# A change to a kernel

A Trainium2 kernel in raw Bass. Each change is traced through the code before it is run; then its result is given, and at the end why.

## The inputs

From the reference program:

~~~python
D_MODEL = 1024
BATCH = 1
SEQ = 256
DEPTH = 2
D_MIX = D_MODEL
HEAD_DIM = 64
A_HEADS = 6
A_DIM = A_HEADS * HEAD_DIM
IDX_HEADS = 4
IDX_DIM = 64
TOPK_MAX = 256
Q_BLOCK = 128
B_HEADS = 6
B_DK = 64
B_DV = 64
B_DIM = B_HEADS * B_DV
HGRN_CHUNK = 64
C_GROUPS = 4
C_DIM = D_MIX - A_DIM - B_DIM
C_GROUP_DIM = C_DIM // C_GROUPS
C_CHUNK = 128
ROPE_THETA = 10000.0
F_DENSE = 2816
N_EXPERTS = 8
TOP_K = 2
F_EXPERT = 3584
N_DENSE = (DEPTH + 1) // 2
N_MOE = DEPTH // 2
EPS = 1e-6
IN_WIDTHS = (A_DIM, HEAD_DIM, HEAD_DIM, IDX_HEADS * IDX_DIM, IDX_DIM, IDX_HEADS, B_HEADS * B_DK, B_HEADS * B_DK, B_HEADS * B_DV, B_HEADS * B_DV, 2 * C_DIM)
IN_DIM = sum(IN_WIDTHS)
NSA_HEADS = 6
NSA_KV_GROUPS = 2
NSA_REP = NSA_HEADS // NSA_KV_GROUPS
N_BRANCH = 3
CMP_LEN = 32
CMP_STRIDE = 16
CMP_HIDDEN = 2 * HEAD_DIM
SEL_BLOCK = 64
SEL_TOP_N = 16
WINDOW = 512
NSA_Q_BLOCK = 32
MLA_HEADS = 5
MLA_Q_RANK = 256
MLA_KV_RANK = 128
MLA_NOPE_DIM = 64
MLA_ROPE_DIM = 32
MLA_V_DIM = 64
def setup_inputs(seed=0):
    out = dict(first_inputs(seed))
    for name, value in second_inputs(seed + 1).items():
        if name != "x":
            out[name + "_2"] = value
    return out
def setup_inputs(seed=0):
    import zlib
    import numpy as np
    out = dict(_drawn_inputs(seed))
    spreads = {}
    factors = {'hgrn_out_norm': 5.238,
     'gmlp_vnorm_g': 7.005,
     'gmlp_vnorm_b': 5.12,
     'gmlp_b_s': 7.888,
     'ln1_gain_2': 2.981,
     'cmp_pos_k_2': 8.0,
     'cmp_pos_v_2': 11.847,
     'mla_q_norm_2': 8.0,
     'mla_kv_norm_2': 8.0,
     'ret_gn_gain_2': 6.437,
     'ln2_gain_2': 4.414}
    for name, (base, spread) in spreads.items():
        noise = np.random.default_rng([zlib.crc32(name.encode()), seed]).standard_normal(out[name].shape)
        drawn = base * np.exp(spread * noise) if base else spread * noise
        out[name] = __import__('jax').numpy.asarray(drawn.astype(out[name].dtype))
    for name, factor in factors.items():
        out[name] = (out[name] * factor).astype(out[name].dtype)
    return out
~~~

## The kernel

This version passes the check below. Parts that the changes do not touch are left out, as marked.

~~~python
from contextlib import ExitStack
import numpy as np
import concourse.bass as bass
from concourse import mybir
F32 = mybir.dt.float32
I32 = mybir.dt.int32
ALU = mybir.AluOpType
ACT = mybir.ActivationFunctionType
AX = mybir.AxisListType.X
P = 128
S = 256
D = 1024
KD = D // P
DEPTH = 2
HD = 64
EPS = 1e-6
NEG = -1e30
# ... lines 18 to 54 left out
    def rates(theta, dim, heads, at, width=P):
# ... lines 56 to 87 left out
def vector_rows():
    at = [0, 0, 0]
# ... lines 90 to 92 left out
                             (1, "b_ada", 96), (2, "cmp_pos_k_2", 32), (2, "cmp_pos_v_2", 32)):
        VEC[name] = (tile, at[tile])
        VEC_LOADS.append((name, tile, at[tile], rows))
        at[tile] += rows
    for name, rows in (("onorm", 2), ("ret_gain", 6)):
        VEC[name] = (0, at[0])
# ... lines 99 to 105 stand in the diff
DENSE_ADA = [(0, 10), (0, 11)] + [(1, i) for i in range(12)]
LATE_SUMS = range(6, 10)
D_UNITS = (F_DENSE // 256 + 1) // 2
DENSE_ADA_AT = (0, 2, 4, 6, 8, 10, 12, 12, 13, 13, 14, 14, 15, 16)
def d_pairs(u):
    return min(2, F_DENSE // 256 - 2 * u)
# ... lines 112 to 118 left out
def stream_items():
    before = [("ada", 0, i) for i in range(4)]
    experts, after = [], []
    for layer in range(DEPTH):
# ... lines 123 to 130 left out
        if layer == 0:
            for n in range(2 * D_UNITS):
                kind, u = dense_step(n)
                out += [(kind, u), (kind + "room", u)]
                out += [("ada", *DENSE_ADA[i]) for i, step in enumerate(DENSE_ADA_AT) if step == n - 1]
            for n in range(len(ffn_groups(F_DENSE))):
                out.append(("down", n))
                out += [("ada", *DENSE_ADA[i]) for i, step in enumerate(DENSE_ADA_AT) if step == n + 2 * D_UNITS]
# ... lines 139 to 145 left out
    for layer in range(DEPTH):
# ... lines 147 to 157 left out
PLACE = {item: n for n, item in enumerate(BEFORE)}
PLACE.update({item: FIRST_EXPERT + n for n, item in enumerate(EXPERTS)})
PLACE.update({item: FIRST_AFTER + n for n, item in enumerate(AFTER)})
# ... lines 161 to 169 left out
    def at(self, engine, *name):
        if self.known is None:
            return 1
        return self.known[(engine, *name)]
    def now(self, engine):
        return self.last[engine]
def program(nc, given, out, known, stop=None, dumps=None):
    count = Counts(known)
    up, at, now = count.up, count.at, count.now
    with ExitStack() as ctx:
# ... lines 180 to 191 left out
        mods = sb("mods", [P, DEPTH, 48])
        gain = sb("gain", [P, 4, KD])
        lower = sb("lower", [P, DEPTH, 3])
        stat = sb("stat", [P, 128])
        table = sb("table", [P, 4, 2, S])
        SCR = sb("scratch", [P, 13200])
        acc = ctx.enter_context(nc.psum_tensor("acc", [P, 4, 512], F32))
# ... lines 199 to 221 left out
        pe_done, act_done = sem("pe_done"), sem("act_done")
        dve_done, pool_done = sem("dve_done"), sem("pool_done")
# ... lines 224 to 258 left out
        for n, item in enumerate(BEFORE):
            note(n, item)
        before_experts = dict(counts)
        for i, item in enumerate(EXPERTS):
# ... lines 263 to 268 left out
        for i, item in enumerate(AFTER):
# ... lines 270 to 277 left out
        def w_cols(item, width):
            return slot_of(item)[:, 0:KD * width].rearrange("p (k f) -> p k f", k=KD)
        def by_rows(w):
            return w.rearrange("(k p) f -> p k f", p=P)
        g = given
        def loads(item):
            kind = item[0]
            s = slot_of(item)
            if kind == "ada":
                return [(w_cols(item, 512), by_rows(g["w_ada"][item[1]])[:, :, item[2] * 512:item[2] * 512 + 512])]
            if item[0] == "in2" and item[2] == 0:
                w = by_rows(g["w_in_2"][item[1]])
                v = w_cols(item, 512)
# ... lines 291 to 296 stand in the diff
                return [(w_cols(item, b - a), by_rows(w)[:, :, a:b])]
            if kind in ("out1", "out2"):
                w = g["w_out" if kind == "out1" else "w_out_2"][item[1]]
                return [(w_cols(item, 512), by_rows(w)[:, :, item[2] * 512:item[2] * 512 + 512])]
            if kind.endswith("room"):
                return []
            if kind in ("sgate", "srise"):
                n, first = P * d_pairs(item[1]), S * item[1]
                v = s[:, 0:2 * KD * n].rearrange("p (k h c) -> p k h c", k=KD, h=2)
                w = by_rows(g["ffn_w_gate" if kind == "sgate" else "ffn_w_up"][0])
# ... lines 307 to 311 left out
            if kind == "sup":
                v = s.rearrange("p (k h c) -> p k h c", k=KD, h=2)
                w = by_rows(g["w_up_2"][item[1]])
# ... lines 315 to 328 left out
            if kind == "router":
                return [(s[:, 0:64].rearrange("p (k e) -> p k e", k=KD), by_rows(g["moe_w_router"][0]))]
# ... lines 331 to 335 left out
            if kind == "mla":
                l = item[1]
                return [(s[:, 0:960].rearrange("p (k f) -> p k f", k=2), by_rows(g["mla_w_uq_2"][l])),
# ... lines 339 to 347 left out
        for n, item in enumerate(BEFORE):
# ... lines 349 to 353 left out
        for i, item in enumerate(AFTER):
# ... lines 355 to 367 left out
        FIRST = slice(CONST["ident"][0], CONST["ones"][0] + P)
        REST = slice(2 * P, CONSTS.shape[1])
# ... lines 370 to 375 left out
        for l in range(DEPTH):
# ... lines 377 to 384 left out
        def body_sync(sp):
# ... lines 386 to 388 left out
            for n, item in enumerate(BEFORE):
                if stop is not None and n >= stop[0]:
                    break
                if n == 4:
                    for b, name in enumerate(("positions", "positions_2")):
# ... lines 394 to 398 left out
                for place, src in loads(item):
                    sp.dma_start(place, src).then_inc(landed[n % SLOTS], 16)
            if stop is None:
                sources = {"egate": g["moe_w_gate"], "eup": g["moe_w_up"], "edown": g["moe_w_down"]}
                def expert_load(item, n, which):
# ... lines 404 to 411 left out
                    else:
                        ks = SLOT // w
                        sp.dma_start(ring[:, n % SLOTS, :].rearrange("p (k f) -> p k f", k=ks),
                                     by_rows(src)[:, ks * b:ks * b + ks, f:f + w]).then_inc(landed[n % SLOTS], 16)
                for i, item in enumerate(EXPERTS):
# ... lines 417 to 419 left out
                with sp.Fori(1, NE) as e:
                    which = sp.value_load(m_order[0:1, bass.ds(e, 1)], min_val=0, max_val=NE - 1)
                    for i, item in enumerate(EXPERTS):
# ... lines 423 to 430 left out
                for i, item in enumerate(AFTER):
                    n = FIRST_AFTER + i
                    sp.wait_ge(*free_of(n - SLOTS))
                    for place, src in loads(item):
                        sp.dma_start(place, src).then_inc(landed[n % SLOTS], 16)
        accv = acc[:, :, :].rearrange("p b (h t) -> p (b h) t", t=S)
        T0, T1 = slice(0, P), slice(P, S)
# ... lines 438 to 453 left out
        def start_pool(pool):
            pool.wait_ge(dve_done, at("dve", "rows cleared"))
            for place, src in vec_loads:
                pool.dma_start(place, src).then_inc(params_landed, 16)
# ... lines 458 to 505 left out
        def tables_dve(dve):
# ... lines 507 to 509 left out
            for i, (b, rate) in enumerate(((0, "rate64"), (1, "rate64"), (1, "rate16"), (1, "rate32"))):
# ... lines 511 to 515 left out
            for part in TWO_PI_PARTS:
                settle(dve, "dve", dve_done)
                for i in range(4):
                    dve.scalar_tensor_tensor(ang[:, i, :], turns[:, i, :], -float(part), ang[:, i, :], ALU.mult, ALU.add)\
# ... lines 520 to 530 left out
        def ada_vec_pe(pe, i, bank, bank_read):
            item = ("ada", 0, i)
            w = w_cols(item, 512)
# ... lines 534 to 540 left out
            for later in range(2):
                for q in range(4):
                    k = 2 * q + later
                    mm = pe.matmul(acc[32 * q:32 * q + 32, bank, :], weights[:, k, :], w[:, k, :], start=not later, stop=bool(later),
                                   skip_group_check=True)
            mm.then_inc(freed_by_pe, 1)
        def ada_vec_act(act, i, bank):
# ... lines 548 to 550 left out
            act.activation(part_sum[i % 2], acc[:, bank, :], ACT.Copy).then_inc(act_done, up("act", "ada parts", i))
        def ada_sum_pe(pe, i, place, place_read):
# ... lines 553 to 555 left out
            for j in range(4):
                mm = pe.matmul(place[:, j:j + 1], part_sum[i % 2][:, j * P:(j + 1) * P], ones[:, 0:1], start=True, stop=True,
                               skip_group_check=True)
            mm.then_inc(pe_done, up("pe", "ada sum", i))
        def ada_mods_dve(dve, first, last, place):
            dve.wait_ge(pe_done, at("pe", "ada sum", last))
            a, b = 4 * first, 4 * last + 4
            dve.tensor_tensor(mods[:, 0, a:b], place, columns("b_ada", a, b - a), ALU.add).then_inc(dve_done, up("dve", "mods", 0, last))
# ... lines 564 to 566 left out
        def ada_dve(dve, l, i):
            item = ("ada", l, i)
            w = w_cols(item, 512)
# ... lines 570 to 606 left out
        def norm_act(act, tag, x_ready, scale_of, shift_of, place=None, wait_scale=(), between=lambda: None):
            place = hT if place is None else place
# ... lines 609 to 615 left out
            for k in range(KD):
                act.wait_ge(dve_done, at("dve", "scaled", tag, k))
                act.activation(place[:, k, :], hT[:, k, :], ACT.Identity, scale=scale_of(k),
# ... lines 619 to 629 left out
        def keep_busy_pe(pe, n, bank=acc):
            for _ in range(n):
                pe.matmul(bank[:, 0, 0:S], ones, K("slot_ids"), start=True, stop=True)
# ... lines 633 to 639 left out
        def root_act(act, wait, name, place):
            act.wait_ge(dve_done, wait)
            act.activation(place, place, ACT.Sqrt).then_inc(act_done, up("act", *name))
        def inverse_root_dve(dve, name, place):
            dve.wait_ge(act_done, at("act", *name))
            dve.reciprocal(place, place).then_inc(dve_done, up("dve"))
# ... lines 646 to 662 left out
        def joint_norm_act(act, x_ready):
            for k in JOINT_ORDER:
                act.wait_ge(*x_ready(k))
                act.activation(hT[:, k, :], xT[:, k, :], ACT.Square).then_inc(act_done, up("act"))
                act.activation(gained_squares[:, k, :], xT[:, k, :], ACT.Square, scale=column("g_final", k))\
                   .then_inc(act_done, up("act", "squares", JOINT, k))
            act.wait_ge(dve_done, at("dve", "joint spread"))
            act.activation(rstd, rstd, ACT.Sqrt, scale=EPS).then_inc(act_done, up("act", "root", JOINT))
            act.activation(first_spread, first_spread, ACT.Sqrt).then_inc(act_done, up("act", "first root"))
        def joint_norm_pe(pe):
            for k in JOINT_ORDER:
                pe.wait_ge(act_done, at("act", "squares", JOINT, k))
                for bank, squares in ((3, hT), (2, gained_squares)):
                    mm = pe.matmul(wrk[:, bank, 0:S], ones, squares[:, k, :], start=(k == 0), stop=(k == KD - 1))
                    if k == KD - 1:
                        mm.then_inc(pe_done, up("pe", "sum of squares", bank))
# ... lines 679 to 700 left out
        def project_pe(pe, tag, plan, i, bank, bank_read):
            name, item, mode, cols, m, p0, places = plan[i]
# ... lines 703 to 706 left out
            for k in range(KD):
                if i == 0:
                    pe.wait_ge(*h_ready(tag, k))
                if mode == "f":
                    mm = pe.matmul(acc[p0:p0 + m, bank, 0:S], cols(k), hT[:, k, :], start=(k == 0), stop=(k == KD - 1))
                else:
                    t = T0 if mode == "t0" else T1
                    mm = pe.matmul(acc[:, bank, 0:m], hT[:, k, t], cols(k), start=(k == 0), stop=(k == KD - 1))
# ... lines 715 to 718 left out
        def project_pair_pe(pe, tag, entries, bank, bank_read):
            for name, item, mode, cols, m, p0, places in entries:
# ... lines 721 to 723 left out
            for k in range(KD):
                mms = [pe.matmul(acc[p0:p0 + m, bank, 0:S], cols(k), hT[:, k, :], start=(k == 0), stop=(k == KD - 1), skip_group_check=True)
                       for name, item, mode, cols, m, p0, places in entries]
            for mm, entry in zip(mms, entries):
                mm.then_inc(pe_done, up("pe", "proj", tag, entry[0]))
        def project_act(act, tag, plan, i, bank):
            name, item, mode, cols, m, p0, places = plan[i]
            if i + 1 == len(plan) or plan[i + 1][1] != item:
                act.wait_ge(freed_by_pe, freeing(item))
            else:
# ... lines 734 to 741 stand in the diff
            name, tile, turn, tab, p0, rows = entry
            pe.wait_ge(*tile_ready)
            if bank_read:
                pe.wait_ge(*bank_read)
            pe.matmul(acc[p0:p0 + rows, bank, 0:S], K(turn)[p0:p0 + rows, p0:p0 + rows], tile, start=True, stop=True)\
              .then_inc(pe_done, up("pe", "rope", tag, name))
        def rope_tile_dve(dve, tag, i, entry, bank, tile_ready):
# ... lines 749 to 753 left out
            dve.wait_ge(pe_done, at("pe", "rope", tag, name))
            dve.tensor_tensor(b, acc[p0:p0 + rows, bank, 0:S], table[p0:p0 + rows, tab, 1, :], ALU.mult)\
               .then_inc(dve_done, up("dve"))
            settle(dve, "dve", dve_done)
            dve.tensor_tensor(tile, a, b, ALU.add).then_inc(dve_done, up("dve", "rope", tag, name))
        def rope_pe(pe, tag, plan, ready):
            for i, entry in enumerate(plan):
                before = (dve_done, at("dve", "rope", tag, plan[i - 2][0])) if i >= 2 else None
                rope_tile_pe(pe, tag, entry, i % 2, before, (act_done, ready(entry[0])))
        def rope_dve(dve, tag, plan, ready):
            for i, entry in enumerate(plan):
                rope_tile_dve(dve, tag, i, entry, i % 2, (act_done, ready(entry[0])))
        def outproj_first_pe(pe, item, h, ms, ks):
            w = w_cols(item, 512)
# ... lines 768 to 772 left out
        def outproj_more_pe(pe, item, h, ms, ks):
            w = w_cols(item, 512)
# ... lines 775 to 777 left out
        def outproj_last_pe(pe, tag, item, h, ks):
            w = w_cols(item, 512)
# ... lines 780 to 794 left out
        def out_waits(tag, items):
            return [(freed_by_pe, freeing(items[m // 4])) if m % 4 >= 2 else (pe_done, at("pe", "out", tag, m | 1))
                    for m in range(KD)]
        Z = lambda o, *shape: carve(SCR, o, *shape)
# ... lines 799 to 807 left out
        def att_scores_pe(pe, tag, pair, branches):
# ... lines 809 to 813 left out
            for t in range(2):
                for u in pair:
                    b = branches[u]
                    lo, hi = spans(b["kind"])[t]
                    mm = pe.matmul(wrk[:, u % 2, lo:hi], b["q"][:, t * P:(t + 1) * P], b["k"][:, 0:hi - lo], start=True, stop=True)
                    if t:
                        mm.then_inc(pe_done, up("pe", "scores", tag, u))
        def att_turn_pe(pe, tag, u, b):
# ... lines 822 to 824 left out
            if b["kind"] == "cmp":
                for t, (lo, hi) in enumerate(spans("cmp")):
                    mm = pe.transpose(wrk[0:15, 2 + u % 2, t * P:(t + 1) * P], a_prob[tag[0]][u % 2][:, lo:hi], ident)
# ... lines 828 to 852 left out
        def att_pe(pe, tag, branches, beside=lambda u: None, late=()):
# ... lines 854 to 856 left out
            for p, pair in enumerate(pairs):
# ... lines 858 to 865 left out
        def att_dve(dve, tag, branches, beside=lambda u: None):
            def masked(u, b):
# ... lines 868 to 872 left out
                for t, (lo, hi) in enumerate(spans(b["kind"])):
                    dve.tensor_tensor_reduce(out=a_score[tag[0]][u % 2][:, lo:hi], in0=wrk[:, u % 2, lo:hi], in1=b["mask"][:, lo:hi],
                                             scale=b["scale"], scalar=3 * NEG, op0=ALU.add, op1=ALU.max,
# ... lines 876 to 878 left out
            def probs(u, b):
                dve.wait_ge(act_done, at("act", "exp", tag, u))
                if b["kind"] == "cmp":
                    for t, (lo, hi) in enumerate(spans("cmp")):
                        dve.tensor_tensor_reduce(out=a_prob[tag[0]][u % 2][:, lo:hi], in0=a_prob[tag[0]][u % 2][:, lo:hi],
                                                 in1=K("cmp_see")[:, lo:hi], scale=1.0, scalar=0.0, op0=ALU.mult, op1=ALU.add,
# ... lines 885 to 890 left out
                for t, (lo, hi) in enumerate(spans(b["kind"])):
                    if b["gate"] is None:
                        ins = dve.tensor_scalar(a_prob[tag[0]][u % 2][:, lo:hi], a_prob[tag[0]][u % 2][:, lo:hi], a_stat(u, 3)[:, t:t + 1],
                                                None, ALU.mult)
                    else:
                        ins = dve.tensor_scalar(a_prob[tag[0]][u % 2][:, lo:hi], a_prob[tag[0]][u % 2][:, lo:hi], a_stat(u, 3)[:, t:t + 1],
# ... lines 897 to 899 left out
            for u, b in enumerate(branches):
# ... lines 901 to 911 left out
        def head_out(dve, tag, u, b, head):
            dve.wait_ge(pe_done, at("pe", "value", tag, u))
            dve.tensor_copy(b["place"], acc[b["p0"]:b["p0"] + HD, head % 2, 0:S]).then_inc(dve_done, up("dve", "head out", tag, head))
        def att_act(act, tag, branches, beside=lambda u: None):
            def exps(u, b):
# ... lines 917 to 919 left out
                for t, (lo, hi) in enumerate(spans(b["kind"])):
                    act.activation(a_prob[tag[0]][u % 2][:, lo:hi], a_score[tag[0]][u % 2][:, lo:hi], ACT.Exp, bias=a_stat(u, 1)[:, t:t + 1],
# ... lines 922 to 924 left out
            for u, b in enumerate(branches):
# ... lines 926 to 934 left out
                    ins = act.activation(a_probT[tag[0]][u % 2], wrk[:, 2 + u % 2, 0:384], ACT.Copy)
                ins.then_inc(act_done, up("act", "probT", tag, u))
        b_q, b_kk, b_f, b_g = Z(0, 3, S), Z(768, 3, S), Z(1536, 3, S), Z(2304, 3, S)
        b_i, c_u, c_v = Z(3072, 2, 384), Z(3840, 2, S), Z(4352, 2, S)
        s_q, s_k, s_iq, s_ik = Z(4864, 3, S), Z(5632, 1, S), Z(5888, 2, S), Z(6400, 1, S)
        s_v, s_iw = Z(6656, 2, HD), Z(6784, 2, 4)
        s_mask, s_work = Z(6800, 384), Z(7184, 384)
# ... lines 942 to 948 stand in the diff
                return [(tile[HD * p:HD * p + HD, 0, :], ACT.Copy, scale) for p in range(2)]
            plan = [(f"bi{t}", items[4], f"t{t}", cols(4, 0, 384), 384, 0, [(b_i[:, t, :], ACT.Copy, 1.0)]) for t in range(2)]
            plan += [(f"bf{j}", items[3], "f", cols(3, P * j, P), P, 0,
                      [(b_f[:, j, :], ACT.Sigmoid, 1.0), (b_kk[:, j, :], ACT.Sigmoid, -1.0)]) for j in range(3)]
# ... lines 953 to 964 stand in the diff
            tiles = [("iq0", s_iq[:, 0, :]), ("iq1", s_iq[:, 1, :]), ("ik", s_ik[:, 0, :]), ("ak", s_k[:, 0, :])]
            tiles += [(f"aq{j}", s_q[:, j, :]) for j in range(3)]
            return [(name, tile, "turn64", 0, 0, P) for name, tile in tiles]
        def index_pe(pe, l, pair):
            if pair == 0:
                pe.wait_ge(dve_done, at("dve", "rope", ("1", l), "ik"))
                for b in range(2):
# ... lines 972 to 975 left out
            for part in range(2):
                for h in (2 * pair, 2 * pair + 1):
                    p0 = HD * (h % 2)
                    q, k = s_iq[p0:p0 + HD, h // 2, :], s_ik[p0:p0 + HD, 0, :]
                    if part == 0:
# ... lines 981 to 984 left out
        def index_act(act, l, pair):
            for h in (2 * pair, 2 * pair + 1):
# ... lines 987 to 989 left out
                act.activation(s_relu[h % 2], acc[:, h % 2, 0:384], ACT.Relu, scale=IDX_SCALE).then_inc(act_done, up("act", "index", l, h))
        IDX_SCALE = float(HD) ** -0.5
        QT = ((0, P), (P, 384))
        def index_dve(dve, l, pair):
            for h in (2 * pair, 2 * pair + 1):
                dve.wait_ge(act_done, at("act", "index", l, h))
                for t, (lo, hi) in enumerate(QT):
                    if h == 0:
                        ins = dve.tensor_scalar(s_work[:, lo:hi], s_relu[0][:, lo:hi], s_iw[:, t, 0:1], None, ALU.mult)
                    else:
                        ins = dve.scalar_tensor_tensor(s_work[:, lo:hi], s_relu[h % 2][:, lo:hi], s_iw[:, t, h:h + 1],
                                                       s_work[:, lo:hi], ALU.mult, ALU.add)
# ... lines 1002 to 1005 left out
        def topk_rounds_dve(dve, n):
            for _ in range(n):
                settle(dve, "dve", dve_done)
                for t, (lo, hi) in enumerate(QT):
                    dve.max(stat[:, 8 * t:8 * t + 8], s_work[:, lo:hi]).then_inc(dve_done, up("dve"))
                settle(dve, "dve", dve_done)
                for t, (lo, hi) in enumerate(QT):
                    dve.match_replace(s_work[:, lo:hi], stat[:, 8 * t:8 * t + 8], s_work[:, lo:hi], TAKEN)\
# ... lines 1014 to 1019 left out
        def branches1(l):
            out = []
            for h in range(6):
                p0, j = HD * (h % 2), h // 2
                out.append(dict(q=s_q[p0:p0 + HD, j, :], k=s_k[p0:p0 + HD, 0, :], v=lambda t: s_v[:, t, :], mask=s_mask, head=h,
                                kind="causal", scale=float(HD) ** -0.5, gate=None, first=True, last=True, p0=p0,
                                place=mixT[p0:p0 + HD, j, :],
                                ready=[(dve_done, at("dve", "rope", ("1", l), "aq2")), (dve_done, at("dve", "band end", l))] if h == 0 else [],
# ... lines 1028 to 1109 left out
        SCAN = HD // 2
# ... lines 1111 to 1171 left out
        def inter_pe(pe, l, a):
# ... lines 1173 to 1175 left out
            for b in range(1, NB):
                for h in range(2):
                    rows = slice(HD * h, HD * h + HD)
# ... lines 1179 to 1200 left out
        def block_keys_act(act, l, j):
            act.wait_ge(dve_done, at("dve", "w", l, j))
            act.activation(grid(r_kdec)[:, :, C - 1 - j:C - j], grid(r_w[j % 2])[:, :, C - 1:C], ACT.Copy)\
               .then_inc(act_done, up("act", "kdec", l) if j == C - 1 else up("act", "kdec part", l, j))
# ... lines 1205 to 1222 left out
        def weigh_dve(dve, l, j):
            f, q, p = grid(b_f), grid(b_q), grid(r_p)
            n, qw = band(j)
            if j:
                settle(dve, "dve", dve_done)
                if j >= 2:
                    dve.wait_ge(act_done, at("act", "kdec part", l, j - 2))
# ... lines 1230 to 1275 left out
        def states_dve(dve, l, a):
# ... lines 1277 to 1279 left out
            for i in range(HD // SCAN):
                part = r_state[a][:, SCAN * i:SCAN * (i + 1), :].rearrange("p v b -> p (v b)")
                dve.tensor_tensor_scan(part, wide, part, 0.0, ALU.mult, ALU.add)\
# ... lines 1283 to 1288 left out
        def head_norm_dve(dve, l):
# ... lines 1290 to 1298 left out
            for lo, hi in ((0, 2), (2, 3)):
                n = (hi - lo) * S
                dve.tensor_tensor(mixT[:, 3 + lo:3 + hi, :], r_o[:, lo:hi, :], wrk[:, 1 + lo // 2, 0:n].rearrange("p (a t) -> p a t", t=S), ALU.mult)\
                   .then_inc(dve_done, up("dve", "b out", l) if lo else up("dve"))
# ... lines 1303 to 1395 left out
        def d_adas(n):
            return [i for i, step in enumerate(DENSE_ADA_AT) if step == n]
# ... lines 1398 to 1492 left out
        def residual_of(tag):
            return lambda k: (dve_done, at("dve", "residual", tag, k))
        def x_ready(l):
            return residual_of(("ffn", 0)) if l else (lambda k: (act_done, at("act", "x")))
        def act_from(wait_names):
            return lambda name: at("act", "proj", wait_names, name)
# ... lines 1499 to 1506 stand in the diff
        INDEXED_AT = {4: 0, 5: 1}
        ROUNDS_AT = {6: 1, 7: 1, 8: 1, 9: 1, 10: 1, 11: 1, 12: 1, 13: 1}
        FIRST_BESIDE = len(FIRST_STEPS)
        def steps1(l):
            steps = FIRST_STEPS
            for j in range(C):
                steps += BESIDE_BANDS[l].get(j, ())
# ... lines 1514 to 1518 left out
        def bank1_read(l, n, bank):
            users = [i for i in range(n) if bank1(i) == bank]
            return step1_read(l, users[-1]) if users else None
        def step1_read(l, n):
            kind, _, name = steps1(l)[n].partition(" ")
# ... lines 1524 to 1529 left out
            return dve_done, at("dve", "rope", ("1", l), name)
# ... lines 1531 to 1537 left out
        def step1_pe(pe, l, step):
            n = number1(l, step)
            kind, _, name = step.partition(" ")
            bank, bank_read = bank1(n), bank1_read(l, n, bank1(n))
            if kind == "p":
                plan, i = plan1_place(l, name)
                if name == "ik":
                    project_pair_pe(pe, ("1", l), (plan[i], plan[plan1_place(l, "ak")[1]]), bank, bank_read)
                else:
                    project_pe(pe, ("1", l), plan, i, bank, bank_read)
            elif kind == "a":
                ada_vec_pe(pe, int(name), bank, bank_read)
            elif kind == "s":
                ada_sum_pe(pe, int(name), acc[:, bank, 0:4], bank_read)
            else:
                i, entry, ready = rope1_entry(l, name)
                rope_tile_pe(pe, ("1", l), entry, bank, bank_read, ready)
        def step1_act(act, l, step):
            n = number1(l, step)
            kind, _, name = step.partition(" ")
            if kind == "p":
                plan, i = plan1_place(l, name)
                if name == "bg0":
                    act.wait_ge(dve_done, at("dve", "index", l, 3))
                project_act(act, ("1", l), plan, i, bank1(n))
# ... lines 1563 to 1568 stand in the diff
            kind, _, name = step.partition(" ")
            if kind == "r":
                i, entry, ready = rope1_entry(l, name)
                rope_tile_dve(dve, ("1", l), i, entry, bank1(n), ready)
            elif kind == "s":
                ada_mods_dve(dve, int(name), int(name), acc[:, bank1(n), 0:4])
        ATTENDED, RECURRENT = (0, 1, 2, 6, 7), (3, 4, 5)
        head_mods = wrk[:, 2, 0:16]
        def block1_pe(pe, l):
# ... lines 1578 to 1592 left out
            for j in range(C):
# ... lines 1594 to 1596 left out
                for step in BESIDE_BANDS[l].get(j, ()):
# ... lines 1598 to 1609 left out
            items = out_items("out1", l)
            pe.wait_ge(dve_done, at("dve", "o", l))
            outproj_first_pe(pe, items[1], 1, range(0, 2), ATTENDED[3:])
            head_sums_pe(pe, l)
            pe.wait_ge(dve_done, at("dve", "head out", ("1", l), 5))
            outproj_first_pe(pe, items[0], 0, range(2), ATTENDED)
            head_roots_pe(pe, l)
            outproj_first_pe(pe, items[0], 0, range(2, 4), ATTENDED)
            outproj_more_pe(pe, items[1], 1, range(0, 2), ATTENDED[:3])
            outproj_first_pe(pe, items[1], 1, range(2, 4), ATTENDED)
            pe.wait_ge(dve_done, at("dve", "b out", l))
            for h in range(2):
                outproj_last_pe(pe, tag, items[h], h, RECURRENT)
            norm_pe(pe, ("ffn", l))
        def block1_act(act, l):
# ... lines 1625 to 1638 left out
            for j in range(C):
                block_keys_act(act, l, j)
                for step in BESIDE_BANDS[l].get(j, ()):
# ... lines 1642 to 1654 left out
        def block1_dve(dve, l):
# ... lines 1656 to 1668 left out
            for j in range(C):
# ... lines 1670 to 1676 left out
                for step in BESIDE_BANDS[l].get(j, ()):
# ... lines 1678 to 1745 left out
        def tile_columns(g, j):
            if tiles_of(g) == 4:
                return slice(j * P, (j + 1) * P)
            return slice(2 * P * (j // 2) + j % 2, 2 * P * (j // 2) + 2 * P, 2)
# ... lines 1750 to 1797 left out
                dve.tensor_tensor(m_cmp[2 + t], m_cmp[2 + t], K("before").rearrange("p (a b) -> p a b", a=NE), ALU.mult)\
# ... lines 1799 to 1843 left out
        def order_dve(dve):
# ... lines 1845 to 1850 left out
            dve.tensor_tensor(o_same, o_same, K("before").rearrange("p (a b) -> p a b", a=NE), ALU.mult).then_inc(ordered, 1)
# ... lines 1852 to 1857 left out
            for b in range(2):
                place = K("slot_ids")[:, b * (NE // 2):(b + 1) * (NE // 2)].unsqueeze(2).broadcast_to([P, NE // 2, NE])
                here = o_here.rearrange("p (q b) e -> p b q e", b=2)[:, b]
                if b == 0:
                    for q, r in ((0, 0), (2, 1), (1, 2), (3, 3)):
                        ins = dve.tensor_tensor(here[:, q:q + 1], rank[:, 0:1], place[:, r:r + 1], ALU.is_equal)
                    ins.then_inc(ordered, 1)
                else:
                    dve.tensor_tensor(here, rank, place, ALU.is_equal).then_inc(ordered, 1)
            dve.wait_ge(ordered, 7)
            values = [all_routes[:, i, 0:NE] for i in range(4)] + [K("slot_ids")[:, 0:NE], m_true]
            for i, v in enumerate(values):
# ... lines 1870 to 1884 left out
        def experts_any_pe(pe):
# ... lines 1886 to 1891 left out
            def rise(e, g, width):
# ... lines 1893 to 1895 left out
                for j in range(tiles_of(g)):
                    i = first_tile(g) + j
                    pe.wait_ge(ffn_act, e * UP_TILES + (base + i - 3))
                    for kind, lo in (("egate", 0), ("eup", S)):
                        for item in expert_items(kind, g):
                            w = expert_cols(item)
                            for k, at_ in item_ks(item):
                                mm = pe.matmul(wrk[:, j % 4, lo:lo + width], w[:, at_, tile_columns(g, j)], hT[:, k, 0:width],
# ... lines 1904 to 2021 left out
        def rows_at(e, half):
            return slice(half * LIGHT, half * LIGHT + LIGHT)
        def quarter(c):
            return slice(c * THIRTY, c * THIRTY + THIRTY)
# ... lines 2026 to 2045 left out
        def experts_few_pe(pe):
# ... lines 2047 to 2058 left out
            def rise(e, g):
                for kind, lo in (("egate", GATE_AT), ("eup", UP_AT)):
                    banks_read(e, g, kind)
                    for item in expert_items(kind, g):
                        arrive(e, item)
                        w = expert_cols(item)
                        for k, at_ in item_ks(item):
                            for c in range(EXPERT_GROUPS[g][1] // 512):
                                mm = pe.matmul(flat_wrk[:, lo + c * 512:lo + (c + 1) * 512], hT[:, k, 0:P], w[:, at_, c * 512:(c + 1) * 512],
                                               start=(k == 0), stop=(k == KD - 1), skip_group_check=True)
                        mm.then_inc(freed_by_pe, 1)
            def rise_light(e, g):
                n2, n4 = half_width(g), quarter_width(g)
                for kind, lo in (("egate", GATE_AT), ("eup", UP_AT)):
                    banks_read(e, g, kind)
                    for item in expert_items(kind, g):
                        arrive(e, item)
                        w = expert_cols(item)
                        def halves():
                            for k, at_ in item_ks(item):
                                for h in range(2):
                                    mm = pe.matmul(flat_wrk[h * HD:h * HD + HD, lo:lo + n2], hT[:, k, 0:HD], w[:, at_, h * n2:(h + 1) * n2],
                                                   start=(k == 0), stop=(k == KD - 1), skip_group_check=True)
                            return mm
                        def quarters():
                            for k, at_ in item_ks(item):
                                for c in range(4):
                                    mm = pe.matmul(flat_wrk[quarter(c), lo + n2:lo + n2 + n4], hT[:, k, LIGHT:MIDDLE],
# ... lines 2087 to 2098 left out
            def turn_columns(e, g, c):
                if tiles_of(g) == 4:
                    return slice(c * P, (c + 1) * P)
                return slice(2 * P * (c // 2) + c % 2, 2 * P * (c // 2) + 2 * P, 2)
# ... lines 2103 to 2218 left out
        def experts_few_act(act):
# ... lines 2220 to 2229 left out
            def gates(e, g, place, width):
                act.wait_ge(*expert_freed(e, "egate", g))
                act.wait_ge(ffn_act, tile_of(e, first_tile(g)))
                act.activation(place[:, 0:width], flat_wrk[:, GATE_AT:GATE_AT + width], ACT.Silu).then_inc(ffn_silu, tiles_of(g))
# ... lines 2234 to 2252 left out
        def experts_few_dve(dve):
# ... lines 2254 to 2290 left out
            def slices(e):
                for g in range(E_LAST + 1):
# ... lines 2293 to 2296 left out
                    silu, held, _ = held_by(e)
# ... lines 2298 to 2343 left out
        def plan2(l):
            items = [("in2", l, i) for i in range(len(IN2))]
            w = [w_cols(items[i], b - a) for i, (a, b) in enumerate(IN2)]
            def cols(i, c, n):
                return lambda k: w[i][:, k, c:c + n]
            def tile(name, i, c, place, func=ACT.Copy, scale=1.0, m=P, p0=0):
                return (name, items[i], "f", cols(i, c, m), m, p0, [(place[p0:p0 + m], func, scale)])
            def rows(name, i, c, n, place, func=ACT.Copy):
                return [(f"{name}{t}", items[i], f"t{t}", cols(i, c, n), n, 0, [(place[:, t, 0:n], func, 1.0)]) for t in range(2)]
            def heads5(name, i, c, place, func=ACT.Copy, scale=1.0):
                return [tile(name + "0", i, c, place[:, 0, :], func, scale, HD, HD),
                        tile(name + "1", i, c + HD, place[:, 1, :], func, scale),
                        tile(name + "2", i, c + HD + P, place[:, 2, :], func, scale)]
# ... lines 2357 to 2376 left out
        def cmp_blocks(src):
            for g_ in range(2):
                v = src[HD * g_:HD * g_ + HD, 0, :].rearrange("p (c b) -> p b c", b=16)
                for par in range(2):
                    for later in range(2):
                        yield (slice(HD * par, HD * par + HD), slice(8 * later, 8 * later + 8), slice(15 * g_, 15 * g_ + 15),
                               v[:, par:16:2, later:later + 15])
        def key_blocks_act(act, l):
            act.wait_ge(dve_done, at("dve", "rope", ("2", l), "nkc"))
# ... lines 2386 to 2451 left out
        def latent_sums_pe(pe, l, bank, bank_read):
# ... lines 2453 to 2456 left out
            pe.matmul(acc[:, bank, S:2 * S], ones, l_tmp3[:, 2, :], start=True, stop=True).then_inc(pe_done, up("pe", "latent sums", l))
# ... lines 2458 to 2461 left out
        def latent_sums_dve(dve, l, bank):
            dve.wait_ge(pe_done, at("pe", "latent sums", l))
            dve.tensor_scalar(l_tmp[:, 0:S], acc[:, bank, 0:S], 1.0 / 256, EPS, ALU.mult, ALU.add).then_inc(dve_done, up("dve"))
# ... lines 2465 to 2474 left out
        def shared_key_act(act, l):
            act.wait_ge(dve_done, at("dve", "rope", ("2", l), "kpe"))
# ... lines 2477 to 2484 left out
        STEPS = STEPS_FIRST + tuple(step for steps in BESIDE for step in steps)
# ... lines 2486 to 2491 left out
        def step_read(l, n):
            kind, _, name = STEPS[n].partition(" ")
# ... lines 2494 to 2500 left out
        def step_pe(pe, l, n):
            kind, _, name = STEPS[n].partition(" ")
            bank, bank_read = 2 + n % 2, step_read(l, n - 2) if n >= 2 else None
# ... lines 2504 to 2511 left out
            else:
                entries = mla_entries(l)
                _, m, width, parts, place = [entry for entry in entries if entry[0] == name][0]
# ... lines 2515 to 2522 left out
        def step_act(act, l, n):
            kind, _, name = STEPS[n].partition(" ")
# ... lines 2525 to 2527 left out
            elif kind == "m":
                entries = mla_entries(l)
                _, m, width, parts, place = [entry for entry in entries if entry[0] == name][0]
# ... lines 2531 to 2534 left out
                act.activation(place, acc[0:m, 2 + n % 2, 0:width], ACT.Copy).then_inc(act_done, up("act", "mla", l, name))
        def step_dve(dve, l, n):
            kind, _, name = STEPS[n].partition(" ")
# ... lines 2538 to 2545 left out
        def branches2(l):
            out = []
            for i, br, g_ in [(i, br, g_) for i in range(3) for br in range(3) for g_ in range(2)]:
# ... lines 2549 to 2557 left out
                out.append(dict(q=q, k=k, v=v, mask=K("cmp_hide") if br == 0 else K("causal"), kind="cmp" if br == 0 else "causal",
                                scale=float(HD) ** -0.5, gate=lambda t, c=3 * h + br: n_gate[:, t, c:c + 1], first=br == 0,
# ... lines 2560 to 2563 left out
            for h in range(5):
                p0 = HD * (h % 2)
                out.append(dict(q=l_q[0:96, h, :], k=l_k[0:96, h, :], v=lambda t, h=h: l_v[:, t, HD * h:HD * h + HD],
                                mask=K("causal"), kind="causal", scale=96.0 ** -0.5, gate=None, first=True, last=True, p0=p0, head=6 + h,
                                place=mixT[p0:p0 + HD, 3 + h // 2, :], mask_ready=[],
# ... lines 2569 to 2576 left out
        def ret_pe(pe, l):
# ... lines 2578 to 2616 left out
            items = out_items("out2", l)
# ... lines 2618 to 2670 left out
        def late_norm_act(act, tag, x_ready, gain_of):
            for k in range(KD):
                act.wait_ge(*x_ready(k))
                act.activation(late_squares[:, k, :], xT[:, k, :], ACT.Square).then_inc(act_done, up("act", "squares", tag, k))
                act.activation(hT[:, k, :], xT[:, k, :], ACT.Identity, scale=gain_of(k), bias=0.0).then_inc(act_done, up("act", "h", tag, k))
# ... lines 2676 to 2990 left out
        def end_act(act):
# ... lines 2992 to 2999 left out
            act.wait_ge(dve_done, at("dve", "end scale"))
# ... lines 3001 to 3014 left out
        def end_dve(dve):
# ... lines 3016 to 3019 left out
            dve.reciprocal(end_root, end_root).then_inc(dve_done, up("dve", "end scale"))
# ... lines 3021 to 3026 left out
        def _(sp):
# ... lines 3028 to 3036 left out
        def _(pool):
# ... lines 3038 to 3044 left out
        def _(act):
# ... lines 3046 to 3055 left out
        def _(pe):
# ... lines 3057 to 3066 left out
        def _(dve):
# ... lines 3068 to 3090 left out
def kernel(**inputs):
# ... lines 3092 to 3095 left out
    _, count = written(None, arrays, _bacc)
    nc, _ = written(count.names, arrays, _bacc)
    r = _run(nc, [{f"in_{name}_dram": a for name, a in arrays.items()}], core_ids=[0])
    return r.results[0]["out_0_dram"]
~~~

## The check

Each version is built for the chip and then run in the instruction-level simulator with its race detector on. The run must end, and the outputs must be finite and agree with the reference within bounds. A version can fail by a data race, a semaphore race, a deadlock, NaN or inf, wrong values, a read of memory that it has not written, or a refusal by the build. The simulator fills memory that was never written with NaN and refuses most reads of bytes that still belong to an earlier tile.

## Change 1, to the kernel above

~~~diff
--- before.py
+++ after.py
@@ -99,7 +99,7 @@
         at[0] += rows
     assert max(at) <= P
 vector_rows()
-IN1 = [(0, 512), (512, 836), (836, 1220), (1220, 1604), (1604, 1988), (1988, 2372), (2372, 2884)]
+IN1 = [(0, 448), (512, 836), (836, 1220), (1220, 1604), (1604, 1988), (1988, 2372), (2372, 2884)]
 IN2 = [(0, 512), (512, 1024), (1024, 1426), (1426, 1906), (1906, 2226), (2226, 2546), (2546, 2866)]
 IN1_ORDER = (4, 3, 2, 1, 6, 0, 5)
 ADA_BY_PE = 10
@@ -291,6 +291,10 @@
                 heads = v[:, :, 0:384].rearrange("p k (i g d) -> p k i g d", i=3, g=2)
                 src = w[:, :, 0:384].rearrange("p k (g i d) -> p k i g d", i=3, g=2)
                 return [(heads[:, :, i, q], src[:, :, i, q]) for i in range(3) for q in range(2)] + [(v[:, :, 384:512], w[:, :, 384:512])]
+            if item[0] == "in1" and item[2] == 1:
+                w = by_rows(g["w_in"][item[1]])
+                v = w_cols(item, 388)
+                return [(v[:, :, 0:324], w[:, :, 512:836]), (v[:, :, 324:388], w[:, :, 448:512])]
             if kind in ("in1", "in2"):
                 a, b = (IN1 if kind == "in1" else IN2)[item[2]]
                 w = g["w_in" if kind == "in1" else "w_in_2"][item[1]]
@@ -734,8 +738,8 @@
                 act.wait_ge(pe_done, at("pe", "proj", tag, name))
             n = S if mode == "f" else m
             lo, hi = (p0, p0 + m) if mode == "f" else (0, P)
-            for j, (place, func, scale) in enumerate(places):
-                act.activation(place, acc[lo:hi, bank, 0:n], func, scale=scale)\
+            for j, (place, func, scale, *part) in enumerate(places):
+                act.activation(place, acc[lo:hi, bank, part[0] if part else slice(0, n)], func, scale=scale)\
                    .then_inc(act_done, up("act", "proj", tag, name) if j == len(places) - 1 else up("act"))
         rope_tmp = [SCR[:, 12176 + 256 * i:12176 + 256 * (i + 1)] for i in range(4)]
         def rope_tile_pe(pe, tag, entry, bank, bank_read, tile_ready):
@@ -942,7 +946,7 @@
         s_relu = [Z(2304, 384), Z(2688, 384)]
         def plan1(l):
             items = [("in1", l, i) for i in range(len(IN1))]
-            w = [w_cols(items[i], b - a) for i, (a, b) in enumerate(IN1)]
+            w = [w_cols(items[i], 388 if i == 1 else b - a) for i, (a, b) in enumerate(IN1)]
             def cols(i, c, n):
                 return lambda k: w[i][:, k, c:c + n]
             def both(tile, scale=1.0):
@@ -953,12 +957,12 @@
             plan += [(f"bq{j}", items[2], "f", cols(2, P * j, P), P, 0, [(b_q[:, j, :], ACT.Copy, 1.0)]) for j in range(3)]
             plan += [(f"iq{j}", items[1], "f", cols(1, P * j, P), P, 0, [(s_iq[:, j, :], ACT.Copy, 1.0)]) for j in range(2)]
             plan += [("ik", items[1], "f", cols(1, 256, HD), HD, 0, both(s_ik))]
-            plan += [(f"iw{t}", items[1], f"t{t}", cols(1, 320, 4), 4, 0, [(s_iw[:, t, :], ACT.Copy, 0.5)]) for t in range(2)]
+            plan += [(f"iw{t}", items[1], f"t{t}", cols(1, 320, 4 + HD), 4 + HD, 0,
+                      [(s_iw[:, t, :], ACT.Copy, 0.5, slice(0, 4)), (s_v[:, t, :], ACT.Copy, 1.0, slice(4, 4 + HD))]) for t in range(2)]
             plan += [(f"cv{t}", items[6], f"t{t}", cols(6, 256, 256), 256, 0, [(c_v[:, t, :], ACT.Gelu, 1.0)]) for t in range(2)]
             plan += [(f"cu{j}", items[6], "f", cols(6, P * j, P), P, 0, [(c_u[:, j, :], ACT.Gelu, 1.0)]) for j in range(2)]
             plan += [("ak", items[0], "f", cols(0, 384, HD), HD, HD, both(s_k))]
             plan += [(f"aq{j}", items[0], "f", cols(0, P * j, P), P, 0, [(s_q[:, j, :], ACT.Copy, 1.0)]) for j in range(3)]
-            plan += [(f"av{t}", items[0], f"t{t}", cols(0, 448, HD), HD, 0, [(s_v[:, t, :], ACT.Copy, 1.0)]) for t in range(2)]
             plan += [(f"bg{j}", items[5], "f", cols(5, P * j, P), P, 0, [(b_g[:, j, :], ACT.Silu, 1.0)]) for j in range(3)]
             return plan
         def rope1(l):
@@ -1499,8 +1503,8 @@
         FIRST_STEPS = ("p bi0", "p bi1", "p bf0", "p bf1", "p bf2", "p bq0", "p bq1", "p bq2")
         BESIDE_BANDS = [{0: ("p iq0",), 1: ("p iq1", "r iq0"), 2: ("p ik", "r iq1"), 3: ("p iw0", "p iw1", "r ik"), 4: ("p cv0",), 5: ("p cv1",),
                          6: ("p cu0",), 7: ("p cu1",), 8: ("p aq0", "r ak"), 9: ("p aq1", "r aq0"), 10: ("p aq2", "r aq1"),
-                         11: ("p av0", "r aq2"), 12: ("p av1",)} for _ in range(DEPTH)]
-        BESIDE_BANDS[0].update({12: ("p av1", "a 4", "a 5"), 13: ("s 4", "p bg0", "s 5"), 14: ("p bg1", "p bg2"),
+                         11: ("r aq2",)} for _ in range(DEPTH)]
+        BESIDE_BANDS[0].update({12: ("a 4", "a 5"), 13: ("s 4", "p bg0", "s 5"), 14: ("p bg1", "p bg2"),
                                 15: ("a 6", "a 7", "s 6", "a 8", "s 7", "a 9", "s 8", "s 9")})
         BESIDE_BANDS[1].update({13: ("p bg0",), 14: ("p bg1",), 15: ("p bg2",)})
         STATS_AT, CENTRED_AT, WS_TURNED_AT, WS_MIXED_AT = 6, 8, 11, 12
@@ -1563,6 +1567,8 @@
                 if name == "ik":
                     project_act(act, ("1", l), plan, plan1_place(l, "ak")[1], bank1(n))
             elif kind == "a":
+                if name == "4":
+                    act.wait_ge(dve_done, at("dve", "rope", ("1", l), "aq2"))
                 ada_vec_act(act, int(name), bank1(n))
         def step1_dve(dve, l, step):
             n = number1(l, step)
~~~

### Trace

1. The diff, hunk by hunk.
- `IN1[0]` narrows from (0, 512) to (0, 448).
- `loads` gains a branch for `("in1", l, 1)`: two DMAs into a 388-wide slot view.
- `project_act` accepts an optional PSUM column slice per place.
- `plan1` views item 1 at width 388.
- The `iw{t}` entries become 68 columns wide with two places, `s_iw` and `s_v`. The `av{t}` entries go.
- `BESIDE_BANDS` loses `p av0` and `p av1`.
- `step1_act` waits for the rope of `aq2` before `a 4`.

2. Are the weight columns right? The input widths give q 0:384, k 384:448, v 448:512, index q 512:768, index k 768:832 and index weights 832:836. The slot view of item 1 holds 512:836 at 0:324 and 448:512 at 324:388. `cols(1, 320, 68)` therefore takes four index weights and then 64 v columns. `iq` reads 0:256 and `ik` reads 256:320, as before. The k stride is 388 in both `w_cols(item, 388)` in `loads` and the view in `plan1`. Item 0 has stride 448 in both places, through `b - a`; `ak` reads 384:448, its end, and `aq2` reads 256:384. Every value lands where it is read.

3. Extents: 8 × 388 = 3104 floats and 8 × 448 = 3584, both under the 4096 that the 512-wide items already use. The source and destination shapes are [128, 8, 324] and [128, 8, 64] on both sides. The partition is dim 0 of the slot access, so the DMA form is legal.

4. Item 1 now adds 32 to `landed[n % SLOTS]` instead of 16. Do the consumers wait for 32? The bookkeeping lines are left out. The loops `for n, item in enumerate(BEFORE)` and over `AFTER` that follow `loads` are where such totals could be formed. `("in2", l, 0)` already returns seven pairs, so a varying number of loads per item exists in the passing program. The Trainium skill (DMA: Bandwidth & Descriptors) warns that two DMAs in flight on one semaphore can fill each other's count, so only the combined total is a safe wait. The printed lines show no fixed 16 for a consumer; the total itself stays unseen.

5. The projection matmul for `iw0` writes `acc[:, bank, 0:68]`, 272 bytes of one bank, with `start` at k=0 and `stop` at k=7. ACT then reads 0:4 with scale 0.5 and 4:68 with scale 1.0. The places are `s_iw[:, t, :]`, [128, 4], and `s_v[:, t, :]`, [128, 64]; shapes agree. Other entries have three fields, so `part` is empty and `slice(0, n)` is the old operand. ACT may read PSUM and write SBUF.

6. Is the bank released too early? The name `("act", "proj", tag, "iw0")` goes to `j == len(places) - 1`, the v copy. The first copy takes an unnamed increment. A wait on the named count covers both reads, since each adds one on the strict FIFO of ACT.

7. Freeing of slots. `project_act` waits on `freeing(item)` when `plan[i + 1][1] != item`. For item 1 the last entry is still `iw1`, followed by `cv0`. For item 0 the plan is now `ak`, `aq0`, `aq1`, `aq2`, then `bg0` of item 5, so `aq2` becomes the last. Execution order is `ak` beside `ik` in band 2 and then aq0, aq1, aq2 in bands 8 to 10, so `aq2` is also the last PE read. The matching increment in `project_pe` is left out, but the ACT condition is generic over the plan, and `iw1` uses the same rule.

8. Step numbers. First steps are 0 to 7. Then: iq0 8, iq1 9, r iq0 10, ik 11, r iq1 12, iw0 13, iw1 14, r ik 15, cv0 16, cv1 17, cu0 18, cu1 19, aq0 20, r ak 21, aq1 22, r aq0 23, aq2 24, r aq1 25. Before, av0 was 26, r aq2 27, av1 28, a 4 29. Now r aq2 is 26, a 4 is 27, a 5 is 28, s 4 is 29, bg0 is 30. Steps after the removed pair move by two, so with two alternating banks only `r aq2` changes its bank. `bank1` is left out, but `bank1_read` looks for the latest user of whichever bank is given, so each PE write waits for its real predecessor.

9. Which ordering went with the removed blocks? With alternate banks, old `a 4` at 29 reused the bank of `r aq2` at 27, so its PE part waited for that DVE rope, and `ada_vec_act` came after it. Now 27 reuses the bank of `r aq1` at 25, and that chain is lost. `rope_tmp` fills `SCR` 12176:13200, 1024 floats. `part_sum` has two tiles of 512 columns; its place is unseen, and it could well be that area. The added `act.wait_ge(dve_done, at("dve", "rope", ("1", l), "aq2"))` restores the order. That name sits on the final add, which reads both temporaries, so both rope reads have ended. `a 5` follows on ACT.

10. Can the new wait block for ever? The rope of `aq2` needs its PE turn, which needs the ACT projection of `aq2` in band 10. The ACT wait stands in band 12, later. The old chain made `a 4` depend on the same rope. No cycle shows. In layer 1 there is no `a` step, and band 12 is read with `.get(j, ())`.

11. `s_v` is now written in band 3 instead of 11 and 12. Who else touches `SCR` 6656:6784? Its printed neighbours are `s_ik` up to 6656 and `s_iw` from 6784; `s_ik` is live in bands 2 to 5 and `s_iw` in bands 3 to 5, and no earlier owner of the strip is visible. A scratch tile of the gated branch or the recurrence laid over the dead index tiles after band 5 would now destroy v. Those carvings are left out; nothing printed places one there.

12. Readers of `s_v` are the value matmuls, after `probT`. That copy is issued on ACT long after `iw1`, so the `act_done` count covers the v writes. `branches1` prints `ready` with `aq2` and `band end`, not `av1`. `step1_read` takes its names from the steps. A remaining lookup of `av1` in unseen lines would raise a KeyError in `at`; none is printed.

13. Index bands: `FIRST_STEPS` and bands 0 to 3 keep their order and numbers, so the use of both banks by `index_pe` in band 4 has the same predecessors. `s_iw` is written before the later ACT index copies whose count `index_dve` awaits.

14. Weighing: column order, strides, bank release, slot release and the lost rope order all close on printed lines. The riskiest new access is the early write of `s_v`, `(s_v[:, t, :], ACT.Copy, 1.0, slice(4, 4 + HD))`. Its completion is covered by the named increment on the last place; its long life rests on `s_v = Z(6656, 2, HD)` having no printed alias. The forecast is a pass, with leftover risk in unseen aliases or an unseen `av1` name.

Verdict before the run: it passes the check (chance of passing: 80 in 100).

### Result

The version passed the check.

## Why change 1 passed

A near version failed with a data race:

~~~text
RaceCondition: Single-core race (core 0)
WRITE(scratch) without proper synchronization with prior op READ(scratch) which is DVE instruction #189, but this WRITE is only synchronized with DVE instructions through #183.
Prior Instruction I-14172 : DVE TensorTensor wait:S[dve_done]>=188 out=[dt.float32@scratch_set+5376:[[13200, 128], [1, 256]]] in=[dt.float32@scratch_set+12176:[[13200, 128], [1, 256]], dt.float32@scratch_set+12432:[[13200, 128], [1, 256]]] op=AluOpType.add  update:S[dve_done]++1
[cut]
~~~

From that version to this one:

~~~diff
--- before.py
+++ after.py
@@ -1568,4 +1568,6 @@
                     project_act(act, ("1", l), plan, plan1_place(l, "ak")[1], bank1(n))
             elif kind == "a":
+                if name == "4":
+                    act.wait_ge(dve_done, at("dve", "rope", ("1", l), "aq2"))
                 ada_vec_act(act, int(name), bank1(n))
         def step1_dve(dve, l, step):
~~~

The easiest place to break is ScalarE's write of the `a 4` partial sums into scratch. In the passing kernel `p av0` and `p av1` put `r aq2` at step 27 and `a 4` at step 29. If the two banks alternate (`bank1` is left out), `a 4` reused that rope's bank, and `bank1_read` made its matmuls wait for the rope.

With the pair removed, `r aq2` is step 26 and `a 4` step 27. Its bank predecessor is then `r aq1` at 25, so the bank chain no longer covers `r aq2`.

The near version lacks only `act.wait_ge(dve_done, at("dve", "rope", ("1", l), "aq2"))`. Its message names a DVE add with output at scratch 5376, which is 4864 + 2 × 256, the tile `s_q[:, 2, :]`. It reads 12176 and 12432, the first two `rope_tmp` tiles. That read is DVE #189, while the write was ordered only through #183. The message does not name the writer; likely it is `act.activation(part_sum[i % 2], ...)` for item 4.

The added wait names the increment on that add. The rule comes from the message: an engine's write needs synchronization with another engine's earlier read of the same bytes.

The trace in hindsight. The forecast was right. Step 9 decided it: it found the bank chain lost between steps 27 and 29 of the old order, and closed it with the added wait. Its guess that `part_sum` lies over `rope_tmp` is supported by the near version's message, though the placing line stays unprinted. No step about the code is shown false, but step 14 overstates when it says that bank release, slot release and the rope order all close on printed lines: steps 7, 8 and 9 themselves rest on the unprinted increment in `project_pe`, on `bank1` and on the place of `part_sum`.

Steps 4, 7, 8, 11 and 12 leaned on left-out lines: the landing total, the slot-freeing increment, `bank1`, other scratch tiles, and lookups of `av1`. The pass settles, for this build and the simulator, that none of these fails the check. It does not settle how the two loads on one `landed` semaphore behave on a chip.

To carry over. When steps are removed from a schedule that alternates PSUM banks, recount which earlier step each later one waits for through its bank, and check whether that wait also protected scratch shared with another engine.
